# A change to a kernel

A Trainium2 kernel in Tile. Each change is traced through the code before it is run; then its result is given, and at the end why.

## The inputs

From the reference program:

~~~python
D_MODEL = 1024
BATCH = 1
SEQ = 512
DEPTH = 2
GRID_W = 64
CTX_LEN = 256
EPS = 1e-6
N_MOD = 6
HEAD_DIM = 64
N_Q_HEADS = D_MODEL // 128
N_KV_HEADS = N_Q_HEADS // 4
Q_GROUP = N_Q_HEADS // N_KV_HEADS
Q_W = N_Q_HEADS * HEAD_DIM
KV_W = N_KV_HEADS * HEAD_DIM
Q_BLOCK = 128
ROPE_THETA = 10000.0
ROPE_AXIS_DIM = HEAD_DIM // 2
ROPE_FREQS = ROPE_AXIS_DIM // 2
GMLP_CHUNK = 128
GMLP_GROUPS = 4
GMLP_WIDTH = D_MODEL // 2
GMLP_GROUP_W = GMLP_WIDTH // GMLP_GROUPS
GLA_HEADS = 4
GLA_QK_W = D_MODEL // 4
GLA_V_W = D_MODEL // 2
GLA_DK = GLA_QK_W // GLA_HEADS
GLA_DV = GLA_V_W // GLA_HEADS
GLA_RANK = 16
GLA_TAU = 16.0
GLA_CHUNK = 64
FFN_HIDDEN = 128 * ((8 * D_MODEL // 3 + 127) // 128)
CONV_WIDTH = 3
IN_SPLITS = (GMLP_WIDTH, GMLP_WIDTH, Q_W, KV_W, KV_W, GLA_QK_W, GLA_QK_W, GLA_V_W, GLA_RANK, GLA_RANK, GLA_V_W, D_MODEL, D_MODEL, D_MODEL)
IN_WIDTH = sum(IN_SPLITS)
kernel_name = "hybrid_gated_branch_diffusion_block"
~~~

The reference program's inputs, by name, type and shape:

~~~text
x: float32 [1, 512, 1024]
c: float32 [1, 1024]
ctx: float32 [1, 256, 1024]
c_ctx: float32 [1024]
w_ada: float32 [2, 1024, 6144]
b_ada: float32 [2, 6144]
norm1_g: float32 [2, 1024]
norm2_g: float32 [2, 1024]
w_in: float32 [2, 1024, 6432]
q_norm_g: float32 [2, 64]
k_norm_g: float32 [2, 64]
gmlp_norm_g: float32 [2, 512]
w_spatial: float32 [2, 4, 128, 128]
b_spatial: float32 [2, 4, 128]
w_alpha2: float32 [2, 2, 16, 256]
b_alpha: float32 [2, 2, 256]
gla_norm_g: float32 [2, 512]
w_br_a: float32 [2, 512, 1024]
w_br_b: float32 [2, 512, 1024]
w_br_c: float32 [2, 512, 1024]
w_out: float32 [2, 1024, 1024]
w_ffn_up: float32 [2, 1024, 5632]
conv_w: float32 [2, 3, 5632]
conv_b: float32 [2, 5632]
w_ffn_down: float32 [2, 2816, 1024]
final_norm_g: float32 [1024]
~~~

## The kernel

This version passes the check below. Parts that the changes do not touch are left out, as marked.

~~~python
import math
from contextlib import ExitStack
import numpy as np
import concourse.bass as bass
import concourse.tile as tile
from concourse import mybir
from concourse._compat import with_exitstack
F32 = mybir.dt.float32
F32R = mybir.dt.float32r
I32 = mybir.dt.int32
AF = mybir.ActivationFunctionType
ALU = mybir.AluOpType
PSUM = bass.MemoryType.PSUM
P = 128
D = 1024
KT = 8
TX = 512
TC = 256
TA = TX + TC
# ... lines 20 to 26 left out
C_N1, C_N2, C_BADA, C_QG, C_QGP, C_KG, C_KGP, C_GMG, C_BAL, C_GLG, C_CW, C_CB = (
    0, 8, 16, 64, 65, 66, 67, 68, 72, 76, 80, 80 + 132)
C_LAYER = 80 + 132 + 44
# ... lines 30 to 32 left out
NCV = C_EPS + 2
FB_W = (416, 384, 384)
@with_exitstack
def hybrid_kernel(ctx: ExitStack, tc: tile.TileContext, A: dict, out: bass.AP):
    nc = tc.nc
    V, S, G, TE = nc.vector, nc.scalar, nc.gpsimd, nc.tensor
    cnt = [0]
    ph = ["init"]
    def opened(name, bufs=1, **kw):
        cm = tc.tile_pool(name=name, bufs=bufs, **kw)
        return cm, cm.__enter__()
    def close(cm):
        cm.__exit__(None, None, None)
    def T(pl, shape, tag, dt=F32, bufs=None):
        cnt[0] += 1
        return pl.tile(shape, dt, tag=tag, name=f"{ph[0]}__{tag}_{cnt[0]}", **({} if bufs is None else {"bufs": bufs}))
    cp = ctx.enter_context(tc.tile_pool(name="const", bufs=1))
    wp = ctx.enter_context(tc.tile_pool(name="w", bufs=1))
    tp = ctx.enter_context(tc.tile_pool(name="tmp", bufs=1))
    hp = ctx.enter_context(tc.tile_pool(name="h", bufs=1))
    def tmp(w=TA, dt=F32):
        return T(tp, [P, w], "t", dt, bufs=4)
    def ftmp(w=TA, dt=F32):
        return T(tp, [P, w], "f", dt, bufs=2)
    cv = T(cp, [P, NCV], "cv")
    G.dma_start(out=cv, in_=A["cvec"])
    ident = T(cp, [P, P], "ident")
    G.dma_start(out=ident, in_=A["ident"])
    ones = T(cp, [P, 3, P], "ones")
    G.dma_start(out=ones, in_=A["ones"])
    mods = [T(cp, [P, 48, 2], f"mods{l}") for l in range(2)]
    amod = T(cp, [P, 8, 2], "amod")
    def wload(src, n=D):
        raw = T(wp, [P, D], "wr", bufs=3)
        nc.sync.dma_start(out=raw[:, :n], in_=src)
        return raw
    def make_cond(pl):
        cond = T(pl, [P, 2, D], "cond")
        G.dma_start(out=cond[:, 0, :], in_=A["c_row"].partition_broadcast(P))
        G.dma_start(out=cond[:, 1, :], in_=A["cc_row"].partition_broadcast(P))
        for i in range(2):
            for a in (0, 512):
                th = tmp()
                S.activation(th[:, :512], cond[:, i, a:a + 512], AF.Tanh, scale=0.5)
                V.scalar_tensor_tensor(cond[:, i, a:a + 512], th[:, :512], 1.0, cond[:, i, a:a + 512], ALU.add, ALU.mult)
        V.tensor_scalar(out=cond, in0=cond, scalar1=0.5, scalar2=None, op0=ALU.mult)
        return cond
    def ada(pl, cond, l, chunks, nb):
        for ch in chunks:
            for kt in range(KT):
                old, ph[0] = ph[0], f"ada{l}"
                j = ch * 8 + kt
                w = T(pl, [P, D], "wa", bufs=nb)
                nc.sync.dma_start(out=w, in_=A["w_ada"][l, j])
                for i in range(2):
                    junk = T(pl, [P, D], "junk", dt=mybir.dt.bfloat16, bufs=1)
                    V.scalar_tensor_tensor(junk, w, 1.0, cond[:, i, :], ALU.mult, ALU.mult,
                                           accum_out=mods[l][:, j, i:i + 1])
                if kt == KT - 1:
                    ada_bias(l, ch)
                ph[0] = old
                yield
    def ada_bias(l, ch):
        c0 = l * C_LAYER + C_BADA + ch * 8
        m = mods[l][:, ch * 8:ch * 8 + 8, :]
        V.tensor_tensor(out=m, in0=m, in1=cv[:, c0:c0 + 8].unsqueeze(2).to_broadcast([P, 8, 2]), op=ALU.add)
    def drain(gen, n=None):
        while n is None or n > 0:
            if next(gen, "end") == "end":
                return
            if n is not None:
                n -= 1
    def ranges(W):
        return [(0, 0, TX)] if W == TX else [(0, 0, TX), (1, TX, TA)]
    def colmm(ps, lhsT, rhs, W):
        for _, a, b in ranges(W):
            TE.matmul(out=ps[:, a:b], lhsT=lhsT, rhs=rhs[:, a:b], start=True, stop=True)
    def rstd_of(ps, n):
        y0 = tmp()
        S.activation(y0[:, :n], ps, AF.Abs_reciprocal_sqrt, bias=cv[:, C_EPS:C_EPS + 1])
        y2 = tmp()
        S.activation(y2[:, :n], y0[:, :n], AF.Square, scale=RS2)
# ... lines 115 to 134 stand in the diff
    def set_amod(l, gcol, scale_ch):
# ... lines 136 to 156 stand in the diff
    def wsplit(raw, n):
        wh = T(wp, [P, 512], "wh", F32R, bufs=3)
# ... lines 159 to 183 stand in the diff
        S.activation(t, t, AF.Tanh, scale=GELU_C * GELU_A)
        V.scalar_tensor_tensor(dst, t, 1.0, ps, ALU.add, ALU.mult)
# ... lines 186 to 192 stand in the diff
    for k in range(KT):
        t = T(xin, [P, TA], "xin", bufs=8)
        nc.sync.dma_start(out=t, in_=A["xc"][:, k, :])
        xs.append(t)
    condT = T(xin, [P, 2, KT, 2], "condT")
    G.dma_start(out=condT[:, 0], in_=A["condT"])
    S.activation(condT[:, 1], condT[:, 0], AF.Tanh, scale=0.5)
# ... lines 200 to 208 stand in the diff
        w = wload(A["w_ada0"][:, k, :])
# ... lines 210 to 215 stand in the diff
    for k in range(KT):
        TE.transpose(pst[:, 2 * k:2 * k + 2], shr[:, k * P:(k + 1) * P], ident[0:2, 0:2])
# ... lines 218 to 236 stand in the diff
        atok = [T(gvp, [P, 32], "atok", bufs=6) for _ in range(6)]
        al_cm, alp = opened("al%d" % l, side="right")
        wsp = T(alp, [P, 4, P], "wsp")
        G.dma_start(out=wsp, in_=A["wsp"][l])
        bsp = T(alp, [P, 4, P], "bsp")
        G.dma_start(out=bsp, in_=A["bsp"][l])
        v2 = [T(alp, [P, 512], "v2", bufs=6) for _ in range(ntx)]
        ssv = T(alp, [P, 24], "ssv")
        def v_part(ps, c0, n, tok, o0):
            t = tmp()
            gelu2(v2[tok][:, o0:o0 + n], ps[:, c0:c0 + n], t[:, :n])
            for g in range(n // P):
                j = ftmp()
                gg = o0 // P + g
# ... lines 251 to 271 stand in the diff
                    S.copy(out=atok[tk], in_=ps[:, 256:288])
                    v4 = vst[tk].rearrange("p (a b) -> p a b", b=64)
                    src = ps[:, 128:256].rearrange("p (a b) -> p a b", b=64)
                    split(v4[:, 0:4:3, :], v4[:, 1:3, :], src)
                    S.copy(out=gv[tk][:, 0:P], in_=ps[:, 288:416])
# ... lines 277 to 283 stand in the diff
        if l == 0:
            drain(ada0)
# ... lines 286 to 291 stand in the diff
        yc_h, yc_l = [], []
        gla_cm, gp = opened("gla%d" % l)
        a1T = T(gp, [32, TA], "a1T")
        w2 = T(gp, [32, 4, P], "w2")
        G.dma_start(out=w2, in_=A["w2"][l])
        amask = T(gp, [P, 2, P], "amask", I32)
        G.dma_start(out=amask, in_=A["amask"])
        smask = T(gp, [P, TA], "smask", mybir.dt.bfloat16)
        G.memset(smask, 1.0)
        G.memset(smask[:, ::64], 0.0)
        at = T(psb, [P, 1024], "big")
        for tk in range(6):
            TE.transpose(at[0:32, tk * P:(tk + 1) * P], atok[tk], ident)
        S.copy(out=a1T, in_=at[0:32, :TA])
        def gla_decay(pair):
            ep, em, dcs = [], [], []
            for hd in (2 * pair, 2 * pair + 1):
                pz = T(psb, [P, 1024], "big")
                colmm(pz, w2[:, hd, :], a1T, TA)
                ba = cv[:, lc + C_BAL + hd:lc + C_BAL + hd + 1]
                e_ = T(gp, [P, TA], "E+", bufs=3)
                z_ = T(gp, [P, TA], "E-", bufs=3)
                S.activation(e_, pz[:, :TA], AF.Abs, bias=ba)
                V.tensor_scalar(out=z_, in0=pz[:, :TA], scalar1=ba, scalar2=0.0, op0=ALU.add, op1=ALU.min)
                S.activation(e_, e_, AF.Exp, scale=-1.0)
                ep.append(e_)
                em.append(z_)
            for z_, e_ in zip(em, ep):
                S.activation(e_, e_, AF.Ln, bias=1.0)
            for z_, e_ in zip(em, ep):
                V.tensor_tensor(out=z_, in0=z_, in1=e_, op=ALU.subtract)
                V.tensor_tensor_scan(z_[0:64], smask[0:64], z_[0:64], 0.0, ALU.mult, ALU.add)
                V.tensor_tensor_scan(z_[64:128, ::-1], smask[64:128], z_[64:128, ::-1], 0.0, ALU.mult, ALU.add)
                S.activation(e_, z_, AF.Exp, scale=1.0 / 16)
                S.activation(z_, z_, AF.Exp, scale=-1.0 / 16)
# ... lines 327 to 332 left out
        first = gla_decay(0)
        ph[0] = f"L{l}gmlp"
# ... lines 335 to 337 left out
        V.tensor_scalar(out=ssv[:, :n4], in0=ssv[:, :n4], scalar1=1.0 / P, scalar2=4 * EPS, op0=ALU.mult, op1=ALU.add)
        S.activation(rv[:, :n4], ssv[:, :n4], AF.Abs_reciprocal_sqrt)
        S.activation(rw[:, :n4], rv[:, :n4], AF.Square, scale=RS2)
        V.tensor_tensor(out=rw[:, :n4], in0=rw[:, :n4], in1=ssv[:, :n4], op=ALU.mult)
        V.scalar_tensor_tensor(rv[:, :n4], rw[:, :n4], 1.5, rv[:, :n4], ALU.subtract, ALU.mult, reverse0=True)
        for tk in range(ntx):
            V.tensor_tensor(out=v2[tk].rearrange("p (g c) -> p g c", c=P), in0=v2[tk].rearrange("p (g c) -> p g c", c=P),
                            in1=rv[:, tk * 4:tk * 4 + 4].unsqueeze(2).to_broadcast([P, 4, P]), op=ALU.mult)
        ya_h, ya_l = [], []
        def gmlp_u(g):
            pu = mtile(psb, wload(A["w_u"][l, g]), KT, hh, hl, W)
            u2 = tmp()
            t = tmp()
            gelu2(u2[:, :W], pu[:, :W], t[:, :W])
            return u2
        def gmlp_f(g, u2):
            pf = T(psb, [P, 1024], "big")
            for tk in range(ntx):
                TE.matmul(out=pf[:, tk * P:(tk + 1) * P], lhsT=v2[tk][:, g * P:(g + 1) * P], rhs=wsp[:, g, :],
                          start=True, stop=True)
            f = ftmp()
            V.scalar_tensor_tensor(f[:, :W].rearrange("p (n i) -> p n i", i=P), pf[:, :W].rearrange("p (n i) -> p n i", i=P),
                                   cv[:, lc + C_GMG + g:lc + C_GMG + g + 1],
                                   bsp[:, g, :].unsqueeze(1).to_broadcast([P, ntx, P]), ALU.mult, ALU.add)
            V.scalar_tensor_tensor(f[:, :W], f[:, :W], 0.5, u2[:, :W], ALU.mult, ALU.mult)
            hi, lo = ytile()
            split(hi, lo, f[:, :W])
            ya_h.append(hi)
            ya_l.append(lo)
        prev = None
        for g in range(4):
            u2 = gmlp_u(g)
            if prev is not None:
                gmlp_f(g - 1, prev)
            prev = u2
        gmlp_f(3, prev)
        close(al_cm)
# ... lines 375 to 381 stand in the diff
                yield
                old, ph[0] = ph[0], f"L{l}{name}"
                if m % 2 == 0:
                    raw = wload(A["w_br"][l, gate * 4 + m // 2])
                py = mtile(psb, raw[:, (m % 2) * 512:(m % 2 + 1) * 512], 4, yh, yl, W)
# ... lines 387 to 396 stand in the diff
                    S.activation(hi, th[:, :W], AF.Identity, scale=0.5)
                    V.scalar_tensor_tensor(lo, th[:, :W], 0.5, hi.bitcast(F32), ALU.mult, ALU.subtract)
                    mo[1].append(hi)
                    mo[2].append(lo)
                ph[0] = old
                yield
        fill = merge("mga", 0, 0, ya_h, ya_l)
        ph[0] = f"L{l}gla"
        gb_cm, gb = opened("glb%d" % l, side="right")
        zb = []
        for i in range(2):
            z = T(gb, [P, 4, P], f"zb{i}")
            G.memset(z, 0.0)
            zb.append(z)
        def gla_pair(pair, dk):
            ep, em, dcs = dk
            pq = mtile(psb, wload(A["w_gq"][l, pair]), KT, hh, hl, W)
            qin, kin = ep, em
            for i in range(2):
                for d in range(2):
                    q_ = ep[i][d * 64:d * 64 + 64, :W]
                    V.scalar_tensor_tensor(q_, pq[i * 64:i * 64 + 64, :W], 0.125, q_, ALU.mult, ALU.mult)
            pk = mtile(psb, wload(A["w_gk"][l, pair]), KT, hh, hl, TA)
            kst = []
            for i in range(2):
                for d in range(2):
                    k_ = em[i][d * 64:d * 64 + 64]
                    V.tensor_tensor(out=k_, in0=pk[i * 64:i * 64 + 64, :TA], in1=k_, op=ALU.mult)
                ks = tmp()
# ... lines 426 to 428 left out
                kst.append(ks)
            yield
            kt_, sl, am_ = [], [], [[], []]
            def attend(i):
                for t0, t1 in ((0, 4), (4, 6))[:len(ranges(W))]:
                    n_ = t1 - t0
# ... lines 435 to 446 left out
            for i in range(2):
                pt = T(psb, [P, 1024], "big")
# ... lines 449 to 459 left out
            def useg(i, cs_):
                ho = (2 * pair + i) * P
                pu = []
# ... lines 463 to 470 left out
            def step(i, pu, c0, r0, c, cn):
                n_ = (c - c0) // 2
                V.scalar_tensor_tensor(sl[i][r0:r0 + 64, cn, :], sl[i][r0:r0 + 64, c, :], dcs[i][r0:r0 + 64, c:c + 1],
                                       pu[c % 2][r0:r0 + 64, n_ * P:(n_ + 1) * P], ALU.mult, ALU.add)
            def ctx_states(i):
                pu = useg(i, [8, 9, 10, 11])
# ... lines 477 to 479 left out
            def x_states(i):
                pu = useg(i, list(range(8)))
# ... lines 482 to 484 left out
            def outp(i):
# ... lines 486 to 495 left out
                sq = tmp()
                S.activation(sq[:, :W], po[:, :W], AF.Square)
                o_s = qin[i]
                V.tensor_scalar(out=o_s[:, :W], in0=po[:, :W], scalar1=cv[:, lc + C_GLG + hd:lc + C_GLG + hd + 1],
                                scalar2=None, op0=ALU.mult)
                return sq
            def onorm(i, sq):
                p2 = T(psb, [P, 1024], "big")
                colmm(p2, ones[:, 2, :], sq, W)
                r = rstd_of(p2[:, :W], W)
                V.tensor_tensor(out=qin[i][:, :W], in0=qin[i][:, :W], in1=r[:, :W], op=ALU.mult)
            def ogate(i):
                hd = 2 * pair + i
                pr = mtile(psb, wload(A["w_r"][l, hd]), KT, hh, hl, W)
                o_s, th = qin[i], kin[i]
                S.activation(th[:, :W], pr[:, :W], AF.Tanh, scale=0.5)
                V.scalar_tensor_tensor(th[:, :W], th[:, :W], 1.0, pr[:, :W], ALU.add, ALU.mult)
                V.scalar_tensor_tensor(o_s[:, :W], o_s[:, :W], 0.5, th[:, :W], ALU.mult, ALU.mult)
                hi, lo = ytile()
                split(hi, lo, o_s[:, :W])
                yc_h.append(hi)
                yc_l.append(lo)
            ctx_states(0)
            yield
            attend(1)
            x_states(0)
            yield
            ctx_states(1)
            yield
            sq0 = outp(0)
            x_states(1)
            yield
            onorm(0, sq0)
            sq1 = outp(1)
            ogate(0)
            onorm(1, sq1)
            ogate(1)
# ... lines 533 to 599 stand in the diff
            t, i, qt = u
            r0, q0 = i * 64, qt * P
            kr = keys(qt)
            c0 = kr[0][0]
            qs = qst[t, i]
            ps = T(psb, [P, 1024], "big")
# ... lines 606 to 646 stand in the diff
            if i == 1 and qt == ntx - 1:
                hi, lo = ytile()
# ... lines 649 to 682 stand in the diff
                drain(ada0, 1)
# ... lines 684 to 725 stand in the diff
            for _, a, b in ranges(W):
                V.scalar_tensor_tensor(ac[:, a + 1:b], pu[:, a:b - 1], cwt[0], ac[:, a + 1:b], ALU.mult, ALU.add)
# ... lines 728 to 734 stand in the diff
            V.scalar_tensor_tensor(th[:, :W], th[:, :W], 1.0, g_, ALU.add, ALU.mult)
            V.scalar_tensor_tensor(th[:, :W], th[:, :W], 0.5, v_, ALU.mult, ALU.mult)
            hi = T(fp, [P, W], "act", F32R, bufs=18)
            lo = T(fp, [P, W], "act", F32R, bufs=18)
# ... lines 739 to 746 stand in the diff
                if j not in acts:
                    up(j)
            if g1 < NH:
                up(g1)
            ah = [acts[j][0] for j in range(g0, g1)]
# ... lines 752 to 763 stand in the diff
                    o_ = tmp()
                    V.scalar_tensor_tensor(o_[:, :b - a], xm[k][:, a:b], cv[:, C_FNG + k:C_FNG + k + 1], r[:, :b - a],
                                           ALU.mult, ALU.mult)
                    nc.sync.dma_start(out=out[:, k, a:b], in_=o_[:, :b - a])
            for n_, part in enumerate([[rg] for rg in rgs] if last else [ranges(W)]):
                for m in range(KT):
                    raw = wload(A["w_dn"][l, m, :, g0 * P:g1 * P], (g1 - g0) * P)
# ... lines 771 to 791 stand in the diff
    L, K, M = w.shape
    return np.ascontiguousarray(
        w.reshape(L, K // P, P, M // P, P).transpose(0, 3, 2, 1, 4).reshape(L, M // P, P, K))
def _pc(v):
    return v.reshape(-1, P).T
def _layout(I):
    I = {k: np.asarray(v) for k, v in I.items()}
    L = 2
    f32 = np.float32
    A = {}
    xc = np.concatenate([I["x"][0], I["ctx"][0]], axis=0)
    A["xc"] = np.ascontiguousarray(xc.T.reshape(KT, P, TA).transpose(1, 0, 2))
# ... lines 804 to 806 left out
    A["w_ada0"] = np.ascontiguousarray(wa[0, :, :D].reshape(KT, P, D).transpose(1, 0, 2))
    cT = np.stack([I["c"].reshape(D), I["c_ctx"].reshape(D)], axis=1)
    A["condT"] = np.ascontiguousarray(cT.reshape(KT, P, 2).transpose(1, 0, 2))
    A["w_ada"] = np.ascontiguousarray(wa.transpose(0, 2, 1).reshape(L, 48, P, D))
    w = I["w_in"]
    o = np.cumsum([0, 512, 512, 512, 128, 128, 256, 256, 512, 16, 16, 512, 1024, 1024, 1024])
    u, v, q, k, vv, gq, gk, gv, af, ab, r, ga, gb, gc = [w[:, :, o[i]:o[i + 1]] for i in range(14)]
    groups = [np.concatenate([v[:, :, 384:], vv, af, ab, gv[:, :, :128]], axis=2), gv[:, :, 128:], v[:, :, :384]]
    for i, g in enumerate(groups):
        n = g.shape[2]
        A["w_fb%d" % i] = np.ascontiguousarray(g.reshape(L, KT, P, n).transpose(0, 2, 1, 3).reshape(L, P, KT * n))
    A["w_u"], A["w_k"], A["w_gq"], A["w_gk"], A["w_r"] = _mt(u), _mt(k)[:, 0], _mt(gq), _mt(gk), _mt(r)
    A["w_k"] = np.ascontiguousarray(A["w_k"])
    perm = np.concatenate([np.concatenate([np.arange(t * 64, t * 64 + 64), np.arange((t + 4) * 64, (t + 4) * 64 + 64)])
                           for t in range(4)])
    A["w_q"] = _mt(q[:, :, perm])
    A["w_g"] = np.concatenate([_mt(ga), _mt(gb), _mt(gc)], axis=1)
# ... lines 824 to 841 left out
    for l in range(L):
# ... lines 843 to 846 left out
        cols.append(_pc(I["gmlp_norm_g"][l]))
        ba = I["b_alpha"][l].reshape(2, 4, 64)
        cols.append(np.concatenate([ba[0].T, ba[1].T], axis=0))
        cols.append(_pc(I["gla_norm_g"][l]))
        for t in range(3):
            cols.append(_pc(I["conv_w"][l, t]))
        cols.append(_pc(I["conv_b"][l]))
    cols.append(_pc(I["final_norm_g"]))
    cols += [np.full((P, 1), EPS, f32), np.full((P, 1), 4 * EPS, f32)]
    A["cvec"] = np.ascontiguousarray(np.concatenate(cols, axis=1).astype(f32, copy=False))
    A["ident"] = np.eye(P, dtype=f32)
# ... lines 858 to 861 left out
    t = np.arange(TX)
    inv = (f32(10000.0) ** (-np.arange(16, dtype=f32) / f32(16))).astype(f32)
    d = np.arange(64)
    pos = np.where((d < 32)[:, None], (t // 64)[None], (t % 64)[None]).astype(f32)
    ang = (pos * inv[d % 16][:, None]).astype(f32)
    sgn = np.where(d % 32 < 16, f32(-1), f32(1))[:, None]
    A["cs"] = np.ascontiguousarray(np.stack([np.tile(np.cos(ang), (2, 1)), np.tile(np.sin(ang) * sgn, (2, 1))],
                                            axis=1).astype(f32))
    j = np.arange(P)[:, None]
    i = np.arange(P)[None]
    same = (j // 64) == (i // 64)
    A["amask"] = np.ascontiguousarray(np.stack([same & (j <= i), same & (j >= i)], axis=1).astype(np.int32))
    return A
def kernel(**inputs):
    import concourse.bacc as _bacc
    from concourse.bass_utils import run_bass_kernel_spmd as _run
    arrays = _layout(inputs)
    nc = _bacc.Bacc("TRN2", target_bir_lowering=False, num_devices=1)
    A = {}
    for n, a in arrays.items():
        A[n] = nc.dram_tensor(n, a.shape, mybir.dt.from_np(a.dtype), kind="ExternalInput").ap()
    A["spill"] = nc.dram_tensor("spill", (KT, P, TA), F32, kind="Internal").ap()
    A["xsp"] = nc.dram_tensor("xsp", (KT, P, TX), F32, kind="Internal").ap()
    o = nc.dram_tensor("outT", (P, KT, TX), F32, kind="ExternalOutput").ap()
    with tile.TileContext(nc) as tc:
        with tc.manual_schedule(engines={mybir.EngineType.PE}):
            hybrid_kernel(tc, A, o)
    r = _run(nc, [arrays], core_ids=[0])
    y = r.results[0]["outT"]
    return np.ascontiguousarray(y.transpose(2, 1, 0).reshape(1, TX, D))
~~~

## The check

Each version is built for the chip and then run in the instruction-level simulator with its race detector on. The run must end, and the outputs must be finite and agree with the reference within bounds. A version can fail by a data race, a semaphore race, a deadlock, NaN or inf, wrong values, a read of memory that it has not written, or a refusal by the build. The simulator fills memory that was never written with NaN and refuses most reads of bytes that still belong to an earlier tile. Tile gives a tile its slot at its first write; tiles of one tag take their slots in the order in which the code first writes them, while other ready work may be reordered; a deadlock over slots is found when the kernel is built. The race detector takes semaphore waits and drains, with what follows from them, as order. Queue order serves between TensorE's matmuls and transposes, except in the row-tile case below; on another engine it does not order a compute instruction's write after an earlier compute instruction's read, whatever the distance. It also counts as data races, when nothing orders them, two engines on one PSUM bank and 32-partition quadrant, reads included; two matmuls from different row tiles of one tiling mode into one bank and quadrant; and two Pool instructions in which different Q7 cores both read or both write the same 16 partitions, the cores being counted from each operand's start partition. A wait on an engine's compute instruction covers its earlier compute instructions. Most reads of SBUF or PSUM bytes last written under another tensor's name are refused, padding included.

## Change 1, to the kernel above

~~~diff
--- before.py
+++ after.py
@@ -115,20 +115,18 @@
         V.scalar_tensor_tensor(y2[:, :n], ps, EPS, y2[:, :n], ALU.add, ALU.mult)
         V.scalar_tensor_tensor(y0[:, :n], y2[:, :n], 1.5, y0[:, :n], ALU.subtract, ALU.mult, reverse0=True)
         return y0
-    def sumsq(xs, a, b, psb, tag):
-        n = b - a
-        ss = T(tp, [P, TX], "ss", bufs=2)
-        for k in range(KT):
-            if k == 0:
-                S.activation(ss[:, :n], xs[k][:, a:b], AF.Square)
-            else:
-                sq = tmp()
-                S.activation(sq[:, :n], xs[k][:, a:b], AF.Square)
-                V.tensor_tensor(out=ss[:, :n], in0=ss[:, :n], in1=sq[:, :n], op=ALU.add)
-        yield
+    def acc_sq(ss, k, x):
+        n = x.shape[-1]
+        if k == 0:
+            S.activation(ss[:, :n], x, AF.Square)
+        else:
+            sq = tmp()
+            S.activation(sq[:, :n], x, AF.Square)
+            V.tensor_tensor(out=ss[:, :n], in0=ss[:, :n], in1=sq[:, :n], op=ALU.add)
+    def norm_r(ss, n, psb, tag):
         ps = T(psb, [P, 512], tag)
         TE.matmul(out=ps[:, :n], lhsT=ones[:, 0, :], rhs=ss[:, :n], start=True, stop=True)
-        yield rstd_of(ps[:, :n], n)
+        return rstd_of(ps[:, :n], n)
     def htiles():
         return ([T(hp, [P, TA], "hh", F32R, bufs=8) for _ in range(KT)],
                 [T(hp, [P, TA], "hl", F32R, bufs=8) for _ in range(KT)])
@@ -136,21 +134,15 @@
         c = l * C_LAYER + gcol
         V.scalar_tensor_tensor(amod, mods[l][:, scale_ch * 8:scale_ch * 8 + 8, :], 1.0,
                                cv[:, c:c + 8].unsqueeze(2).to_broadcast([P, 8, 2]), ALU.add, ALU.mult)
-    def modulated(l, xs, rg, shift_ch, h, psb, tag):
+    def h_tile(l, x, k, rg, r, shift_ch, h):
         i, a, b = rg
         n = b - a
-        g = sumsq(xs, a, b, psb, tag)
-        next(g)
-        yield
-        r = next(g)
-        for k in range(KT):
-            t = tmp()
-            sh = mods[l][:, shift_ch * 8 + k, i:i + 1]
-            hi, lo = h[0][k][:, a:b], h[1][k][:, a:b]
-            V.scalar_tensor_tensor(t[:, :n], xs[k][:, a:b], amod[:, k, i:i + 1], r[:, :n], ALU.mult, ALU.mult)
-            S.activation(hi, t[:, :n], AF.Identity, bias=sh)
-            V.scalar_tensor_tensor(lo, t[:, :n], sh, hi.bitcast(F32), ALU.add, ALU.subtract)
-        yield
+        t = tmp()
+        sh = mods[l][:, shift_ch * 8 + k, i:i + 1]
+        hi, lo = h[0][k][:, a:b], h[1][k][:, a:b]
+        V.scalar_tensor_tensor(t[:, :n], x[:, a:b], amod[:, k, i:i + 1], r[:, :n], ALU.mult, ALU.mult)
+        S.activation(hi, t[:, :n], AF.Identity, bias=sh)
+        V.scalar_tensor_tensor(lo, t[:, :n], sh, hi.bitcast(F32), ALU.add, ALU.subtract)
     def split(hi, lo, src):
         S.copy(out=hi, in_=src)
         V.tensor_tensor(out=lo, in0=src, in1=hi.bitcast(F32), op=ALU.subtract)
@@ -159,25 +151,34 @@
         wl = T(wp, [P, 512], "wl", F32R, bufs=3)
         split(wh[:, :n], wl[:, :n], raw)
         return wh, wl
-    def mtile(psb, raw, K, hi, lo, rg, apart=False):
+    def wsplits(raw, K):
+        return [wsplit(raw[:, k0 * P:min(k0 + 4, K) * P], min(4, K - k0) * P) for k0 in range(0, K, 4)]
+    def mm3(ps, w, k, K, hi, lo, rg):
+        c = (k % 4) * P
+        a_h, a_l = w[k // 4][0][:, c:c + P], w[k // 4][1][:, c:c + P]
+        f, e = (k == 0), (k == K - 1)
+        for _, a, b in rg:
+            TE.matmul(out=ps[:, a:b], lhsT=a_h, rhs=hi[k][:, a:b], start=f, stop=False)
+            TE.matmul(out=ps[:, a:b], lhsT=a_h, rhs=lo[k][:, a:b], start=False, stop=False)
+        for _, a, b in rg:
+            TE.matmul(out=ps[:, a:b], lhsT=a_l, rhs=hi[k][:, a:b], start=False, stop=e)
+    def mtile_g(psb, raw, K, hi, lo, rg):
         ps = T(psb, [P, 1024], "big")
         if isinstance(rg, int):
             rg = ranges(rg)
-        w = []
-        for k0 in range(0, K, 4):
-            n = min(4, K - k0)
-            w.append(wsplit(raw[:, k0 * P:(k0 + n) * P], n * P))
-        for grp in ([[r] for r in rg] if apart else [rg]):
-            for k in range(K):
-                c = (k % 4) * P
-                a_h, a_l = w[k // 4][0][:, c:c + P], w[k // 4][1][:, c:c + P]
-                f, e = (k == 0), (k == K - 1)
-                for _, a, b in grp:
-                    TE.matmul(out=ps[:, a:b], lhsT=a_h, rhs=hi[k][:, a:b], start=f, stop=False)
-                    TE.matmul(out=ps[:, a:b], lhsT=a_h, rhs=lo[k][:, a:b], start=False, stop=False)
-                for _, a, b in grp:
-                    TE.matmul(out=ps[:, a:b], lhsT=a_l, rhs=hi[k][:, a:b], start=False, stop=e)
+        w = wsplits(raw, K)
+        for k in range(K):
+            mm3(ps, w, k, K, hi, lo, rg)
+            if k % 4 == 3 and k < K - 1:
+                yield
         return ps
+    def mtile(*a):
+        g = mtile_g(*a)
+        while True:
+            try:
+                next(g)
+            except StopIteration as e:
+                return e.value
     def gelu2(dst, ps, t):
         S.activation(t, ps, AF.Square)
         V.scalar_tensor_tensor(t, t, 1.0 / GELU_A, ps, ALU.add, ALU.mult)
@@ -186,7 +187,7 @@
     spill, xsp = A["spill"], A["xsp"]
     ph[0] = "start"
     cond_cm, condp = opened("cond0")
-    x_cm, xin = opened("xin", side="right")
+    x_cm, xin = opened("xin")
     psn_cm, psn = opened("psn", bufs=1, space=PSUM)
     cond = make_cond(condp)
     xs = []
@@ -200,9 +201,12 @@
     V.scalar_tensor_tensor(condT[:, 0], condT[:, 1], 1.0, condT[:, 0], ALU.add, ALU.mult)
     V.tensor_scalar(out=condT[:, 0], in0=condT[:, 0], scalar1=0.5, scalar2=None, op0=ALU.mult)
     h = htiles()
-    nrm = [modulated(0, xs, rg, 0, h, psn, f"n{rg[0]}") for rg in ranges(TA)]
-    for g in nrm:
-        next(g)
+    sss = []
+    for _, a, b in ranges(TA):
+        ss = T(xin, [P, TX], "ss", bufs=2)
+        for k in range(KT):
+            acc_sq(ss, k, xs[k][:, a:b])
+        sss.append(ss)
     ada0 = ada(condp, cond, 0, (1, 2, 4), 3)
     psh = T(psn, [P, 1024], "psh")
     for k in range(KT):
@@ -210,6 +214,7 @@
         for a in (0, 512):
             TE.matmul(out=psh[0:2, a:a + 512], lhsT=condT[:, 0, k, :], rhs=w[:, a:a + 512], start=(k == 0), stop=(k == 7))
         drain(ada0, 1)
+    rr = [norm_r(sss[i], b - a, psn, f"n{i}") for i, a, b in ranges(TA)]
     shr = T(xin, [2, D], "shr")
     S.copy(out=shr, in_=psh[0:2, :])
     pst = T(psn, [P, 512], "pst")
@@ -218,19 +223,19 @@
     S.copy(out=mods[0][:, 0:8, :], in_=pst[:, 0:16].rearrange("p (k c) -> p k c", c=2))
     ada_bias(0, 0)
     set_amod(0, C_N1, 1)
-    for g in nrm:
-        drain(g)
+    xres = xs
     close(psn_cm)
-    close(x_cm)
     for l in range(2):
         W = TA if l == 0 else TX
         ntx = 6 if l == 0 else 4
         lc = l * C_LAYER
         hh, hl = h
         ph[0] = f"L{l}fb"
-        yp_cm, yp = opened("y%d" % l, side="right")
-        vst = [T(yp, [P, 256], "vst", F32R, bufs=6) for _ in range(6)]
-        qgs = T(yp, [P, 2], "qgs")
+        def h_next(k, rg):
+            h_tile(l, xres[k], k, rg, rr[rg[0]], 0, h)
+        vs_cm, vsp = opened("vst%d" % l, side="right")
+        vst = [T(vsp, [P, 256], "vst", F32R, bufs=6) for _ in range(6)]
+        qgs = T(vsp, [P, 2], "qgs")
         V.tensor_scalar(out=qgs, in0=cv[:, lc + C_QG:lc + C_QG + 2], scalar1=0.125, scalar2=None, op0=ALU.mult)
         gv_cm, gvp = opened("gv%d" % l, side="right")
         gv = [T(gvp, [P, 512], "gv", bufs=6) for _ in range(6)]
@@ -251,21 +256,30 @@
                 S.activation(j[:, :P], v2[tok][:, o0 + g * P:o0 + (g + 1) * P], AF.Square,
                              accum_out=ssv[:, tok * 4 + gg:tok * 4 + gg + 1])
         psf_cm, psf = opened("psf%d" % l, bufs=8, space=PSUM)
-        for gi in ((0, 1, 2) if l == 0 else (2, 0, 1)):
+        for gi in (2, 0, 1):
             n = FB_W[gi]
             toks = range(ntx if gi == 2 else 6)
             pss = [T(psf, [P, 512], "fb") for _ in toks]
             for k in range(KT):
                 if k % 2 == 0:
                     raw = wload(A["w_fb%d" % gi][l, :, k * n:(k + 2) * n], 2 * n)
+                if gi == 2:
+                    for rg in ranges(W):
+                        h_next(k, rg)
+                elif gi == 0 and l == 1:
+                    h_next(k, (1, TX, TA))
                 wh, wl = wsplit(raw[:, (k % 2) * n:(k % 2 + 1) * n], n)
+                if gi == 2 and l == 1 and k == 4:
+                    rr.append(norm_r(sss[1], TC, psf, "fb"))
                 for tk in toks:
                     a, b = tk * P, (tk + 1) * P
                     TE.matmul(out=pss[tk][:, :n], lhsT=hh[k][:, a:b], rhs=wh[:, :n], start=(k == 0), stop=False)
                     TE.matmul(out=pss[tk][:, :n], lhsT=hh[k][:, a:b], rhs=wl[:, :n], start=False, stop=False)
                     TE.matmul(out=pss[tk][:, :n], lhsT=hl[k][:, a:b], rhs=wh[:, :n], start=False, stop=(k == 7))
-                if l == 0:
+                if l == 0 and gi < 2:
                     drain(ada0, 1)
+            if gi == 2 and l == 0 or gi == 0 and l == 1:
+                close(x_cm)
             for tk in toks:
                 ps = pss[tk]
                 if gi == 0:
@@ -277,7 +291,10 @@
                     if tk < ntx:
                         v_part(ps, 0, P, tk, 384)
                 elif gi == 1:
-                    S.copy(out=gv[tk][:, P:512], in_=ps[:, :384])
+                    if tk % 2:
+                        S.copy(out=gv[tk][:, P:512], in_=ps[:, :384])
+                    else:
+                        V.tensor_copy(out=gv[tk][:, P:512], in_=ps[:, :384])
                 else:
                     v_part(ps, 0, 384, tk, 0)
         close(psf_cm)
@@ -286,6 +303,7 @@
             close(cond_cm)
         psb_cm, psb = opened("psb%d" % l, bufs=3, space=PSUM)
         psm_cm, psm = opened("psm%d" % l, bufs=2, space=PSUM)
+        yp_cm, yp = opened("y%d" % l)
         def ytile():
             return T(yp, [P, W], "y", F32R, bufs=12), T(yp, [P, W], "y", F32R, bufs=12)
         ph[0] = f"L{l}gla"
@@ -375,7 +393,8 @@
         def merge(name, step, gate, yh, yl, mo=None):
             for m in range(8):
                 old, ph[0] = ph[0], f"L{l}{name}"
-                pg = mtile(psb, wload(A["w_g"][l, gate * 8 + m]), KT, hh, hl, W)
+                pg = yield from mtile_g(psb, wload(A["w_g"][l, gate * 8 + m]), KT, hh, hl, W)
+                ph[0] = f"L{l}{name}"
                 th = ftmp()
                 S.activation(th[:, :W], pg[:, :W], AF.Tanh, scale=0.5)
                 ph[0] = old
@@ -387,10 +406,10 @@
                 V.scalar_tensor_tensor(th[:, :W], th[:, :W], 1.0, py[:, :W], ALU.add, ALU.mult)
                 if step > 0:
                     pv = T(mo[0], [P, W], "pv", bufs=1)
-                    G.dma_start(out=pv[:, :W], in_=spill[m, :, :W])
+                    nc.sync.dma_start(out=pv[:, :W], in_=spill[m, :, :W])
                     V.tensor_tensor(out=th[:, :W], in0=th[:, :W], in1=pv[:, :W], op=ALU.add)
                 if step < 2:
-                    G.dma_start(out=spill[m, :, :W], in_=th[:, :W])
+                    nc.sync.dma_start(out=spill[m, :, :W], in_=th[:, :W])
                 else:
                     hi = T(mo[0], [P, W], "m", F32R, bufs=16)
                     lo = T(mo[0], [P, W], "m", F32R, bufs=16)
@@ -533,67 +552,75 @@
         for pair in range(2):
             dk = first if pair == 0 else gla_decay(1)
             if pair == 1:
-                drain(fill, 1)
+                drain(fill, 2)
             for _ in gla_pair(pair, dk):
-                drain(fill, 1)
+                drain(fill, 2)
         drain(fill)
         close(gla_cm)
         close(gb_cm)
         close(gv_cm)
         ph[0] = f"L{l}att"
         yb_h, yb_l = [], []
-        close(psm_cm)
-        psm_cm, psm = opened("psv%d" % l, bufs=1, space=PSUM)
         att_cm, ap = opened("att%d" % l)
-        cs = T(ap, [P, 2, TX], "cs")
-        G.dma_start(out=cs, in_=A["cs"])
-        def qk_norm_rope(ps, W_, g, gp_):
+        pre_cm, pp = opened("attp%d" % l)
+        cs = T(pp, [P, 2, TX], "cs")
+        nc.sync.dma_start(out=cs, in_=A["cs"])
+        def qk_rope(ps, W_, g, gp_):
             sq = tmp()
             S.activation(sq[:, :W_], ps[:, :W_], AF.Square)
             sh = tmp()
             V.stream_shuffle(sh[:, :TX], ps[:, :TX], SWAP)
-            qn = T(ap, [P, TA], "qn", bufs=1)
+            qn = T(pp, [P, TA], "qn", bufs=2)
             V.scalar_tensor_tensor(qn[:, :TX], ps[:, :TX], g, cs[:, 0, :], ALU.mult, ALU.mult)
             if W_ > TX:
                 V.tensor_scalar(out=qn[:, TX:W_], in0=ps[:, TX:W_], scalar1=g, scalar2=None, op0=ALU.mult)
             V.scalar_tensor_tensor(sh[:, :TX], sh[:, :TX], gp_, cs[:, 1, :], ALU.mult, ALU.mult)
             V.tensor_tensor(out=qn[:, :TX], in0=qn[:, :TX], in1=sh[:, :TX], op=ALU.add)
-            yield
+            return qn, sq
+        def qk_norm(qn, sq, W_):
             p2 = T(psb, [P, 1024], "big")
             colmm(p2, ones[:, 1, :], sq, W_)
             r = rstd_of(p2[:, :W_], W_)
             V.tensor_tensor(out=qn[:, :W_], in0=qn[:, :W_], in1=r[:, :W_], op=ALU.mult)
-            yield qn
-        fill = merge("mgc", 1, 2, yc_h, yc_l, (ap,))
-        pk = mtile(psb, wload(A["w_k"][l]), KT, hh, hl, TA)
-        gk_ = qk_norm_rope(pk, TA, cv[:, lc + C_KG:lc + C_KG + 1], cv[:, lc + C_KGP:lc + C_KGP + 1])
-        next(gk_)
-        pq = mtile(psb, wload(A["w_q"][l, 0]), KT, hh, hl, W)
-        gq_ = qk_norm_rope(pq, W, qgs[:, 0:1], qgs[:, 1:2])
-        next(gq_)
-        kn = next(gk_)
-        khh = []
+        khh = [T(ap, [P, TA], f"khh{i}", F32R) for i in range(2)]
         kl = T(ap, [P, TA], "kl", F32R)
-        for i in range(2):
-            kk = T(ap, [P, TA], f"khh{i}", F32R)
-            for d in range(2):
-                S.copy(out=kk[d * 64:d * 64 + 64], in_=kn[i * 64:i * 64 + 64])
-            khh.append(kk)
-            V.tensor_tensor(out=kl[i * 64:i * 64 + 64], in0=kn[i * 64:i * 64 + 64],
-                            in1=kk[i * 64:i * 64 + 64].bitcast(F32), op=ALU.subtract)
-        drain(fill, 1)
-        qnext = next(gq_)
-        drain(fill, 1)
-        units = [(t, i, qt) for t in range(4) for i in range(2) for qt in range(ntx)]
-        qst, ys, prs, pts = {}, {}, {}, {}
+        qst = {}
+        def kstack(kn):
+            for i in range(2):
+                kk, r = khh[i], slice(i * 64, i * 64 + 64)
+                for d in range(2):
+                    S.copy(out=kk[d * 64:d * 64 + 64], in_=kn[r])
+                V.tensor_tensor(out=kl[r], in0=kn[r], in1=kk[r].bitcast(F32), op=ALU.subtract)
         def qstack(t, qn):
             for i in range(2):
-                qs = T(ap, [P, W], "qs", F32R, bufs=3)
+                qs = T(ap, [P, W], "qs", F32R, bufs=8)
                 r0, r1 = i * 64, 64 - i * 64
                 S.copy(out=qs[r0:r0 + 64], in_=qn[r0:r0 + 64, :W])
                 V.tensor_tensor(out=qs[r1:r1 + 64], in0=qn[r0:r0 + 64, :W], in1=qs[r0:r0 + 64].bitcast(F32),
                                 op=ALU.subtract)
                 qst[t, i] = qs
+        fill = merge("mgc", 1, 2, yc_h, yc_l, (ap,))
+        pend = None
+        for t in range(-1, 4):
+            if t < 0:
+                ps = mtile(psb, wload(A["w_k"][l]), KT, hh, hl, TA)
+                now = qk_rope(ps, TA, cv[:, lc + C_KG:lc + C_KG + 1], cv[:, lc + C_KGP:lc + C_KGP + 1])
+            else:
+                ps = mtile(psb, wload(A["w_q"][l, t]), KT, hh, hl, W)
+                now = qk_rope(ps, W, qgs[:, 0:1], qgs[:, 1:2])
+            if pend is not None:
+                qk_norm(pend[0], pend[1], TA if t == 0 else W)
+                if t == 0:
+                    kstack(pend[0])
+                else:
+                    qstack(t - 1, pend[0])
+            pend = now
+        qk_norm(pend[0], pend[1], W)
+        qstack(3, pend[0])
+        close(pre_cm)
+        run_cm, rp = opened("attr%d" % l)
+        units = [(t, i, qt) for t in range(4) for i in range(2) for qt in range(ntx)]
+        ys, prs, pts = {}, {}, {}
         def keys(qt):
             return [(0, TX), (TX, TA)] if qt < 4 else [(TX, TA)]
         def scores(u):
@@ -606,41 +633,42 @@
             for a, b in kr:
                 TE.matmul(out=ps[:, a:b], lhsT=qs[:, q0:q0 + P], rhs=khh[i][:, a:b], start=True, stop=False)
                 TE.matmul(out=ps[:, a:b], lhsT=qs[r0:r0 + 64, q0:q0 + P], rhs=kl[r0:r0 + 64, a:b], start=False, stop=True)
-            st = T(ap, [P, 4], "st", bufs=6)
+            st = T(rp, [P, 4], "st", bufs=4)
             V.reduce_max(out=st[:, 0:1], in_=ps[:, c0:TA], axis=mybir.AxisListType.X, negate=True)
-            pr = T(ap, [P, TA], "pr", bufs=3)
+            pr = T(rp, [P, TA], "pr", bufs=2)
             S.activation(pr[:, c0:TA], ps[:, c0:TA], AF.Exp, bias=st[:, 0:1], accum_out=st[:, 1:2])
             V.reciprocal(out=st[:, 2:3], in_=st[:, 1:2])
             V.tensor_scalar(out=pr[:, c0:TA], in0=pr[:, c0:TA], scalar1=st[:, 2:3], scalar2=None, op0=ALU.mult)
             prs[u] = pr
         def turn(u):
             t, i, qt = u
-            c0 = keys(qt)[0][0]
-            k0, qq = c0 // P, qt % 2
+            k0, qq = keys(qt)[0][0] // P, qt % 2
             if qq == 0:
-                pts[t, i, qt // 2] = (T(ap, [P, 6, 256], "pt", F32R, bufs=4), T(ap, [P, 6, 256], "pt", F32R, bufs=4))
+                pts[t, i, qt // 2] = (T(rp, [P, 6, 256], "pt", F32R, bufs=4), T(rp, [P, 6, 256], "pt", F32R, bufs=4))
             pth, ptl = pts[t, i, qt // 2]
             pr = prs.pop(u)
-            pt = T(psb, [P, 1024], "big")
-            for kt in range(k0, 6):
-                TE.transpose(pt[:, kt * P:(kt + 1) * P], pr[:, kt * P:(kt + 1) * P], ident)
-            src = pt[:, c0:TA].rearrange("p (k q) -> p k q", q=P)
-            split(pth[:, k0:6, qq * P:(qq + 1) * P], ptl[:, k0:6, qq * P:(qq + 1) * P], src)
+            for ka in range(k0, 6, 3) if k0 == 0 else (k0,):
+                kb = min(ka + 3, 6)
+                pt = T(psm, [P, 512], "sm")
+                for kt in range(ka, kb):
+                    TE.transpose(pt[:, (kt - ka) * P:(kt - ka + 1) * P], pr[:, kt * P:(kt + 1) * P], ident)
+                src = pt[:, :(kb - ka) * P].rearrange("p (k q) -> p k q", q=P)
+                split(pth[:, ka:kb, qq * P:(qq + 1) * P], ptl[:, ka:kb, qq * P:(qq + 1) * P], src)
         def weigh(u):
             t, i, qt = u
             qh = qt // 2
             k0 = keys(qt)[0][0] // P
             r0, r1 = i * 64, 64 - i * 64
             pth, ptl = pts.pop((t, i, qh))
-            pv = T(psm, [P, 512], "sv", bufs=2)
+            pv = T(psm, [P, 512], "sm")
             for kt in range(k0, 6):
                 vv = vst[kt][:, i * P:(i + 1) * P]
                 TE.matmul(out=pv[:, :256], lhsT=vv, rhs=pth[:, kt, :], start=(kt == k0), stop=False)
                 TE.matmul(out=pv[:, :256], lhsT=vv, rhs=ptl[:, kt, :], start=False, stop=(kt == 5))
-            if (t, 0) not in ys:
-                ys[t, 0] = T(ap, [P, W], "yraw", bufs=1)
-            y = ys[t, 0]
-            yo = T(ap, [P, 256], "yo", bufs=1)
+            if t not in ys:
+                ys[t] = T(rp, [P, W], "yraw", bufs=1)
+            y = ys[t]
+            yo = T(rp, [P, 256], "yo", bufs=1)
             S.copy(out=yo[r0:r0 + 64], in_=pv[r1:r1 + 64, :256])
             V.tensor_tensor(out=y[r0:r0 + 64, qh * 256:qh * 256 + 256], in0=pv[r0:r0 + 64, :256],
                             in1=yo[r0:r0 + 64], op=ALU.add)
@@ -649,34 +677,31 @@
                 split(hi, lo, y)
                 yb_h.append(hi)
                 yb_l.append(lo)
-        qstack(0, qnext)
         nu = len(units)
-        gq_ = None
+        due = 0.0
         for s in range(nu + 4):
             if s < nu:
-                t, i, qt = units[s]
-                if i == 1 and qt == 0 and t < 3:
-                    pq = mtile(psb, wload(A["w_q"][l, t + 1]), KT, hh, hl, W)
-                    gq_ = qk_norm_rope(pq, W, qgs[:, 0:1], qgs[:, 1:2])
-                    next(gq_)
-                if i == 1 and qt == 2 and t < 3:
-                    qstack(t + 1, next(gq_))
                 scores(units[s])
             if 0 <= s - 2 < nu:
                 turn(units[s - 2])
-            if s % 2 == 1 and s < nu:
-                drain(fill, 1)
+            if s < nu and units[s][2] < 4:
+                due += 0.75
+                while due >= 1.0:
+                    drain(fill, 1)
+                    due -= 1.0
             if 0 <= s - 4 < nu and units[s - 4][2] % 2 == 1:
                 weigh(units[s - 4])
         drain(fill)
+        close(run_cm)
         close(att_cm)
+        close(vs_cm)
         if l == 0:
-            cond_cm, condp = opened("cond1")
+            cond_cm, condp = opened("cond1", side="right")
             cond = make_cond(condp)
-            ada0 = ada(condp, cond, 0, (3, 5), 1)
-            ada1 = ada(condp, cond, 1, (1, 0, 2, 4, 3, 5), 1)
+            ada0 = ada(condp, cond, 0, (3, 5), 2)
+            ada1 = ada(condp, cond, 1, (1, 0, 2, 4, 3, 5), 2)
         ph[0] = f"L{l}mgb"
-        mp_cm, mp = opened("m%d" % l)
+        mp_cm, mp = opened("m%d" % l, side="right")
         mh, ml = [], []
         for _ in merge("mgb", 2, 1, yb_h, yb_l, (mp, mh, ml)):
             if l == 0:
@@ -684,42 +709,44 @@
         if l == 0:
             drain(ada0)
         close(yp_cm)
-        close(psm_cm)
-        psm_cm, psm = opened("pso%d" % l, bufs=2, space=PSUM)
         ph[0] = f"L{l}wo"
-        x_cm, xpool = opened("x%d" % l, side="right")
+        x_cm, xpool = opened("x%d" % l)
         xm = [T(xpool, [P, W], "x", bufs=8) for _ in range(KT)]
         rgs = ranges(TA) if l == 0 else [(0, 0, 256), (0, 256, 512)]
         set_amod(l, C_N2, 4)
         h = htiles()
-        nrm = [modulated(l, xm, rg, 3, h, psm, "sm") for rg in rgs]
         def resid(m, ps, rg, gate_ch, x0):
             i, a, b = rg
             V.scalar_tensor_tensor(xm[m][:, a:b], ps[:, a:b], mods[l][:, gate_ch * 8 + m, i:i + 1], x0, ALU.mult, ALU.add)
+        sss = [T(xpool, [P, TX], "ss", bufs=2) for _ in rgs]
         for n_, rg in enumerate(rgs):
+            i, a, b = rg
             for m in range(KT):
-                i, a, b = rg
                 ps = mtile(psb, wload(A["w_o"][l, m]), KT, mh, ml, [rg])
                 x0 = ftmp()
-                G.dma_start(out=x0[:, a:b], in_=A["xc"][:, m, a:b] if l == 0 else xsp[m, :, a:b])
+                nc.sync.dma_start(out=x0[:, a:b], in_=A["xc"][:, m, a:b] if l == 0 else xsp[m, :, a:b])
                 resid(m, ps, rg, 2, x0[:, a:b])
-                if n_ == 1 and m == 3:
-                    next(nrm[0])
-                    next(nrm[0])
-                if l == 0:
-                    drain(ada1, 1)
+                acc_sq(sss[n_], m, xm[m][:, a:b])
+                if n_ == 1 and m == 1:
+                    rr = [norm_r(sss[0], rgs[0][2] - rgs[0][1], psm, "sm")]
         close(mp_cm)
-        next(nrm[1])
         ph[0] = f"L{l}ffn"
-        ff_cm, fp = opened("ffn%d" % l)
+        ff_cm, fp = opened("ffn%d" % l, side="right")
         acts = {}
-        def up_half(j, half, mid=None):
+        def up_half(j, half, first=False):
             jj = half * NH + j
             raw = wload(A["w_up"][l, jj])
-            if mid is None:
+            if not first:
                 pu = mtile(psb, raw, KT, h[0], h[1], W)
             else:
-                pu = mtile(psb, raw, KT, h[0], h[1], rgs, apart=True)
+                pu = T(psb, [P, 1024], "big")
+                w = wsplits(raw, KT)
+                for n_, rg in enumerate(rgs):
+                    for k in range(KT):
+                        h_tile(l, xm[k], k, rg, rr[n_], 3, h)
+                        if n_ == 0 and k == 4:
+                            rr.append(norm_r(sss[1], rgs[1][2] - rgs[1][1], psm, "sm"))
+                        mm3(pu, w, k, KT, h[0], h[1], [rg])
             ac = T(fp, [P, W], "ac", bufs=4)
             cwt = [cv[:, lc + C_CW + tap * 44 + jj:lc + C_CW + tap * 44 + jj + 1] for tap in range(3)]
             S.activation(ac, pu[:, :W], AF.Identity, bias=cv[:, lc + C_CB + jj:lc + C_CB + jj + 1], scale=cwt[1])
@@ -728,7 +755,7 @@
                 V.scalar_tensor_tensor(ac[:, a:b - 1], pu[:, a + 1:b], cwt[2], ac[:, a:b - 1], ALU.mult, ALU.add)
             return ac
         def up(j):
-            g_ = up_half(j, 0, True if j == 0 else None)
+            g_ = up_half(j, 0, j == 0)
             v_ = up_half(j, 1)
             th = ftmp()
             S.activation(th[:, :W], g_, AF.Tanh, scale=0.5)
@@ -739,8 +766,7 @@
             split(hi, lo, th[:, :W])
             acts[j] = (hi, lo)
             if l == 0:
-                drain(ada1, 2)
-        next(nrm[1])
+                drain(ada1, 1)
         groups = [(0, 8), (8, 16), (16, 22)]
         for gi, (g0, g1) in enumerate(groups):
             for j in range(g0, g1):
@@ -752,12 +778,9 @@
             al = [acts[j][1] for j in range(g0, g1)]
             last = g1 == NH
             if last and l == 0:
-                h = htiles()
-                nrm = [modulated(1, xm, rg, 0, h, psm, "sm") for rg in rgs]
                 drain(ada1)
-                set_amod(1, C_N1, 1)
-            elif last:
-                nrm = [sumsq(xm, a, b, psm, "sm") for _, a, b in rgs]
+            if last:
+                sss = [T(xpool, [P, TX], "ss", bufs=2) for _ in rgs]
             def final(rg, r):
                 _, a, b = rg
                 for k in range(KT):
@@ -771,21 +794,31 @@
                     ps = mtile(psb, raw, g1 - g0, ah, al, part)
                     for rg in part:
                         resid(m, ps, rg, 5, xm[m][:, rg[1]:rg[2]])
-                    if last and l == 0 and n_ == 0:
-                        G.dma_start(out=xsp[m], in_=xm[m][:, :TX])
-                    if last and n_ == 1 and m == 3:
-                        next(nrm[0])
-                        r = next(nrm[0])
+                    if l == 0 and not last:
+                        drain(ada1, 2)
+                    if not last:
+                        continue
+                    _, a, b = part[0]
+                    acc_sq(sss[n_], m, xm[m][:, a:b])
+                    if l == 0 and n_ == 0:
+                        nc.sync.dma_start(out=xsp[m], in_=xm[m][:, :TX])
+                    if n_ == 1 and m == 2:
+                        rr = [norm_r(sss[0], rgs[0][2] - rgs[0][1], psm, "sm")]
                         if l == 1:
-                            final(rgs[0], r)
-        next(nrm[1])
-        r = next(nrm[1])
+                            final(rgs[0], rr[0])
+        if l == 0:
+            h = htiles()
+            set_amod(1, C_N1, 1)
+            xres = xm
+        else:
+            rr.append(norm_r(sss[1], 256, psm, "sm"))
         if l == 1:
-            final(rgs[1], r)
+            final(rgs[1], rr[1])
         close(ff_cm)
         if l == 0:
             close(cond_cm)
-        close(x_cm)
+        if l == 1:
+            close(x_cm)
         close(psm_cm)
         close(psb_cm)
 def _mt(w):
~~~

### Trace

1. The diff in order.
 - `acc_sq`/`norm_r` replace `sumsq`; `ss` moves from `tp` to the x pools. `h_tile` replaces `modulated`.
 - `mtile` becomes the generator `mtile_g`, which yields at k=3. `wsplits` and `mm3` are split out.
 - `xin` moves to the left side. `vst`/`qgs` move to a new right pool. `yp` opens later, on the left.
 - The first-branch loop runs in order (2,0,1) and makes h inside it. `x_cm` closes within that loop, for l=1 too.
 - `merge` yields three times per m. The spill DMAs move to the sync queue.
 - GLA drains `fill` by 2. Attention computes all q up front (`qs` bufs=8) and keeps `psm` ("sm", 2 banks). `pt` for the transposes moves from "big" to "sm". `pr` goes to 2 slots and `st` to 4.
 - Fill is paced by `due += 0.75` on units with qt<4.
 - `cond1`, `m` and `ffn` go right, `x` goes left. Norms are split around the FFN.

2. Does `r`, a "t" tile with 4 slots, get starved while `rr` pins it? In layer 0, `rr` pins two slots and `h_tile` uses one at a time. In layer 1, `rr[0]` plus `y0`, `y2` makes three. In `up_half` with `first`, `rr[0]`, `y0`, `y2` and one `t` make four, and `t` needs nothing later. This closes.

3. Are all h bytes written before they are read? For l=1, gi=2 has toks 0..3 and reads columns 0:512, written by `h_next(k, (0,0,512))`. Columns 512:768 are written in gi=0 by `h_next(k, (1, TX, TA))`, before that k's matmuls, with `rr[1]` appended at k=4 of gi=2. gi=1 follows. `sss[1]` lives in the x pool, which closes only after gi=0. This closes.

4. Pool stacks. Left at the start: cond0, xin; xin closes first, then cond0, then y, gla. Right: vst, gv, al, later glb. After attention attr, att and vst close. Then right: cond1, m, and ffn after m closes. Left: y closes, then x opens. Every close is on top of its side.

5. Space in attention for l=0, in bytes: const 2112+512+1536+768+64=4992; w 24576; tmp 18432; h 49152; y 12·3072=36864; vst 6176; att 9216+24576+3072=36864; attr 128+6144+24576+3072+1024=34944. The sum is 212000. Against about 212,800 (224−16, about 208 KiB, as the Trainium skill's SBUF page gives), about 800 are left. FFN for l=0: 97152+28672+18432+67584=211840. Both fit.

6. PSUM: fb uses 8 one-bank slots, with 4+1 live at l=1, gi=2; later 6 banks for "big" and 2 for "sm" make 8. In `up_half` with `first` at l=1, both ranges share a bank, but the second `start` comes after the first group ends; the PSUM page says it clears bits, not data. This closes.

7. Does the pause in `mtile_g` starve "wh" (3 slots)? At the yield k=0..3 have been issued, so only the second half stays pinned and two slots remain. "big" has one pinned, two free, and intervening tiles are released by ACT and DVE work. This closes.

8. `pr` with 2 slots: at s, Exp(s) waits for pr(s−2), read by `turn(s-2)`, issued on PE right after scores(s), with no need of pr(s). This closes.

9. Do the attention rings make a cycle through `fill`? PE is under `manual_schedule`, so it takes its instructions in code order. Tag "y" has 12 slots. After GLA, `yc_h`/`yc_l` hold 8, read by merge "mgc" until its m=7 `py`. Each `ytile` of attention takes 2 and is held for "mgb". So t=0 and t=1 fill 12, and t=2 needs a yc slot.

10. Fill has 3 yields per m (k=3, after tanh, end), so 24 steps; the m=7 `py` is step 24. For l=1: 32 units, step 24 at s=31. `yb` of t=2 is split at s=27 and stalls for a slot. `yraw` (bufs=1) then stays held, so the t=3 weigh of index 25 at s=29 cannot write it, and its "sm" `pv` stays. The other "sm" slot carries turns 28 and 29 through s=30 and 31; the drain at s=31 comes before `weigh` of index 27. Layer 1 would get through.

11. For l=0: ntx=6, 48 units, 12 per t. Units with qt<4 in t=0..2 number 24, giving 18 steps by s=35. s=36..39 gives steps 19, 20, 21 (at 37, 38, 39). s=40, 41 have qt 4, 5: none. Then s=43, 44, 45 give 22, 23, 24. So yc is not free until s=45.

12. Weighs of l=0: index 35 (t=2, i=1, qt=5) at s=39 calls `ytile` and `split(hi, lo, y)`. All 12 "y" slots are held (8 yc, 4 yb), so `S.copy(out=hi...)` waits for step 24 and `yraw` of t=2 stays read-pending. At s=41, `weigh` of index 37 (t=3) fills `pv` in one "sm" slot and copies `yo`, but its add into the new `yraw` has no slot; `pv` and `yo` (bufs=1) stay held.

13. s=42: turn(40) uses the second "sm" slot and frees it. s=43: turn(41) likewise, then step 22, then `weigh` of index 39: its `pv` takes the second "sm" slot, and its `S.copy(out=yo...)` waits for `yo`, whose reader is the stalled add. Both "sm" slots are now held.

14. s=44: scores(44), then `turn(units[42])`, qt=0, wants `pt = T(psm, [P, 512], "sm")`. No slot is free. PE stops there in its order. Steps 23 and 24, whose matmuls alone free yc, lie behind that transpose.
 - The cycle: transpose waits for `pv`, `pv` for `yraw`/`yo`, `yraw` for `split` of t=2, `split` for a "y" slot, the slot for the m=7 `py`, and that for the transpose.
 - Could another engine's reordering break it? Every link but the PE order is a slot or data dependency, so no.

15. The edits that put spill and `xsp` on the sync queue keep Tile's tracked DRAM dependencies. The margin of about 800 bytes is tight but fits. The slot cycle at layer 0, s=44 holds on every schedule, and a deadlock over slots is found at build. The forecast is a deadlock.

Verdict before the run: it deadlocks (chance of passing: 8 in 100).

### Result

The version deadlocked.

~~~text
DeadlockException: Deadlock detected!
Tile L0att__y_1007_5528 (needed by I-5530, InstTensorCopy from kernel.py::147) is waiting for a slot of tag 'y' of pool 'y0' (bufs=12); all of that tag's slots are held by L0att__y_795_4470, L0att__y_796_4471, L0att__y_901_4999, L0att__y_902_5000, L0gla__y_460_2380, L0gla__y_461_2381, L0gla__y_471_2456, L0gla__y_472_2457, L0gla__y_576_3260, L0gla__y_577_3261, L0gla__y_587_3336, L0gla__y_588_3337.
Tile L0att__yraw_1022_5589 (needed by I-5592, InstTensorTensor from kernel.py::673) is waiting for a slot of tag 'yraw' of pool 'attr0' (bufs=1); all of that tag's slots are held by L0att__yraw_916_5060.
Tile L0mgb__wr_1135_6153 (needed by I-6154, InstDMACopy from kernel.py::67) is waiting for a slot of tag 'wr' of pool 'w' (bufs=3); all of that tag's slots are held by L0mgb__wr_1090_5919, L0mgb__wr_1103_5992, L0mgb__wr_1113_6037.
Tile L0mgb__wh_1094_5926 (needed by I-5928, InstTensorCopy from kernel.py::147) is waiting for a slot of tag 'wh' of pool 'w' (bufs=3); all of that tag's slots are held by L0mgb__wh_1092_5922, L0mgc__wh_1038_5634, L0mgc__wh_1056_5753.
Tile L0mgc__yo_1041_5675 (needed by I-5676, InstTensorCopy from kernel.py::672) is waiting for a slot of tag 'yo' of pool 'attr0' (bufs=1); all of that tag's slots are held by L0att__yo_1023_5590.
Tile L0mgc__sm_1047_5691 (needed by I-5692, InstMatmult from kernel.py::654) is waiting for a slot of tag 'sm' of pool 'psm0' (bufs=2); all of that tag's slots are held by L0att__sm_1021_5576, L0mgc__sm_1040_5662.
Tile L0mgc__pr_1044_5685 (needed by I-5686, InstActivation from kernel.py::639) is waiting for a slot of tag 'pr' of pool 'attr0' (bufs=2); all of that tag's slots are held by L0att__pr_1026_5600, L0att__pr_1032_5618.
If the tiles on a line above must be live at the same time, raise bufs= for their tag or give some of them another tag.
  line 919, in kernel: with tile.TileContext(nc) as tc:
~~~

## Trying a fix

Steps 9 to 14 found this: `L0att__y_1007_5528` is the t=2 output at s=39, blocked by eight `L0gla__y` and four `L0att__y`; `L0mgc__sm_1047_5691` is the transpose at s=44. `due += 0.75` delays fill step 24 to s=45; a repair must finish it before s=44.

~~~diff
--- before.py
+++ after.py
@@ -686,5 +686,5 @@
                 turn(units[s - 2])
             if s < nu and units[s][2] < 4:
-                due += 0.75
+                due += 1.0
                 while due >= 1.0:
                     drain(fill, 1)
~~~

Layer 0 has 24 units with qt<4 in t=0..2, so step 24 is issued at s=33, before the `ytile` at s=39; layer 1 reaches it at s=23, before s=27. No pool grows, and a paused merge still leaves two "big" slots. The residual risk is a fault in code behind the deadlock: `mgb`, the reordered norms, or layer 1's delayed context norm. The slot counts there appear to close, so a pass is likely. Chance of passing: 80 in 100.

The patched version passed the check.

The run confirms that one fill step per unit with qt<4 ends the deadlock, and that the code it hid passes in both layers; the patched version was not run on a chip. The patch cures the fault and gives up the 0.75 pacing: layer 0 has no "mgc" step left to interleave after s=33. "must finish it before s=44" is too strong: a second `yraw` slot would break the cycle too, given room beyond the bytes left in step 5.

## Why change 1 failed

A ring's slots come free only when their last access has run, and `manual_schedule` keeps TensorE in code order. So the matmuls that free a slot have to stand ahead of any TensorE instruction that waits, through whatever chain, for that slot.

The kernel before the change also had one "yraw", but `merge` yielded twice per m, two drains came first and one followed at each odd s: all 16 steps were done by s=27, in time for the t=2 output in both layers.

On a chip. The build stops while the instructions are being ordered, so no program exists and nothing reaches a chip.

The trace in hindsight. The forecast was right, and steps 9 to 14 decided it: their count of fill steps and the held lists agree. The sums 212000 and 211840 in step 5 are right, though the 2112 bytes of `cv` rest on left-out lines. The failing run does not settle the reads, norms and later stages of steps 2 and 3; the patched version runs them and passes. Step 10's count for layer 1 under the 0.75 pacing was run in neither.

To carry over. When a change repaces interleaved work that frees a ring's slots, find by step number where the last freeing matmul falls in the TensorE order, and check that no TensorE instruction ahead of it waits, through any chain of held slots, for one of those slots, separately for each layer's unit count.
